# A change to a kernel

A Trainium2 kernel in Tile. Each change is traced through the code before it is run; then its result is given, and at the end why.

## The inputs

From the reference program:

~~~python
D_MODEL = 1024
BATCH = 1
SEQ = 1024
DEPTH = 2
CHUNK = 64
Q_BLOCK = 128
N_MIXERS = 2
N_HEADS = 16
HEAD_DIM = 64
D_ATT = N_HEADS * HEAD_DIM
SSM_GROUP = 16
D_SSM = D_MODEL
N_GROUPS = D_SSM // SSM_GROUP
STATE = 64
_FF_RAW = -(-8 * D_MODEL // 3)
D_FF = -(-_FF_RAW // 256) * 256
N_FOX = (DEPTH + 1) // 2
N_S5 = DEPTH // 2
EPS = 1e-6
DT_MIN = 1e-3
DT_MAX = 1e-1
kernel_name = 'hybrid_fox_s5_sandwich_trunk'
~~~

The reference program's inputs, by name, type and shape:

~~~text
x: float32 [1, 1024, 1024]
fox_w_in: float32 [1, 1024, 4112]
fox_b_f: float32 [1, 16]
fox_q_gain: float32 [1, 64]
fox_k_gain: float32 [1, 64]
fox_w_out: float32 [1, 1024, 1024]
s5_w_in: float32 [1, 1024, 1024]
s5_log_dt: float32 [1, 64]
s5_lam_re: float32 [1, 64, 64]
s5_lam_im: float32 [1, 64, 64]
s5_b_re: float32 [1, 64, 64, 16]
s5_b_im: float32 [1, 64, 64, 16]
s5_c_re: float32 [1, 64, 16, 64]
s5_c_im: float32 [1, 64, 16, 64]
s5_d: float32 [1, 1024]
s5_w_glu: float32 [1, 1024, 1024]
s5_w_out: float32 [1, 1024, 1024]
mix_pre_gain: float32 [2, 1024]
mix_post_gain: float32 [2, 1024]
ffn_pre_gain: float32 [2, 1024]
ffn_post_gain: float32 [2, 1024]
ffn_w_gate: float32 [2, 1024, 2816]
ffn_w_up: float32 [2, 1024, 2816]
ffn_w_down: float32 [2, 2816, 1024]
~~~

## The kernel

This version passes the check below. Parts that the changes do not touch are left out, as marked.

~~~python
import math
from contextlib import ExitStack, nullcontext
import concourse.bass as bass
import concourse.tile as tile
from concourse import mybir
from concourse.masks import make_identity
from concourse._compat import with_exitstack
F32 = mybir.dt.float32
F32R = mybir.dt.float32r
AF = mybir.ActivationFunctionType
ALU = mybir.AluOpType
P = 128
D = 1024
NT = 8
NH = 16
HD = 64
FF = 2816
NF = FF // P
EPS = 1e-6
NEG = -1e30
NPG = 38
LNEXP = 'natural_log_exp_and_others'
MAGIC = 1.5 * 2.0 ** 23
PROJ = (0, 1)
AHEAD = 30
GP = 0
AX = 1.0
LAG = 8
PTB = (2,)
PVB = (3,)
def f32(ap):
    return ap.bitcast(F32)
class Rings:
    def __init__(self, tc, pool, n):
        self.pool, self.n, self.uid, self.r = pool, n, 0, {}
    def set(self, **rings):
        for k, v in rings.items():
            self.r[k] = [list(v), 0]
    def widen(self, ring, pg):
        l, k = self.r[ring][0], self.r[ring][1] % len(self.r[ring][0])
        self.set(**{ring: l[k:k + 1] + [pg] + l[k + 1:] + l[:k]})
    def __call__(self, ring, shape=(P, D), dt=F32):
        r = self.r[ring]
        pg = r[0][r[1] % len(r[0])]
        r[1] += 1
        self.uid += 1
        return self.pool.tile(list(shape), dt, tag=f"p{pg}", name=f"{ring}_{self.uid}")
class Half:
    def __init__(self, parts, hf):
        self.t, self.c = parts, slice(hf * 512, hf * 512 + 512)
    def __getitem__(self, i):
        return self.t[i[1] // 4][:, i[1] % 4, self.c]
class Operands:
    def __init__(self, T):
        self.T, self.F = T, {}
        self.tiles = {n: T.hp.tile([P, 2, 4, 512], F32R, tag="H", name=T.nm(n)) for n in ("B11", "B21", "B22", "T1")}
    def hold(self, n, i):
        if (n, i) not in self.F:
            self.F[n, i] = self.T.R("hold", (P, 4, 256))
        return self.F[n, i]
    def split(self, n, c, src):
        nc, t = self.T.nc, self.tiles[n]
        nc.scalar.copy(t[:, 0, :, c], src)
        nc.vector.tensor_sub(t[:, 1, :, c], src, f32(t[:, 0, :, c]))
    def put(self, xn, tb, banks):
        T, nc = self.T, self.T.nc
        V = nc.vector
        c, h, ch = slice(tb % 4 * P, tb % 4 * P + P), tb % 4 // 2, slice(tb % 2 * P, tb % 2 * P + P)
        ps = []
        for k0 in (0, 4):
# ... lines 71 to 84 left out
    def late(self, n):
        V, F = self.T.nc.vector, self.F
        pages = [[self.T.R("ops", (P, 2, 512), F32R) for _ in range(2)] for _ in range(2)]
        self.tiles[n] = pages
        for h in range(2):
# ... lines 90 to 94 left out
            for kh in range(2):
                s, c = src[:, 2 * kh:2 * kh + 2], slice(h * 256, h * 256 + 256)
                hi, lo = pages[0][kh][:, :, c], pages[1][kh][:, :, c]
                self.T.nc.scalar.copy(hi, s)
                V.tensor_sub(lo, s, f32(hi))
    def __call__(self, n, k):
        t = self.tiles[n]
        if isinstance(t, list):
            return t[0][k // 2][:, k % 2], t[1][k // 2][:, k % 2]
        return t[:, 0, k], t[:, 1, k]
def weave(*streams):
    st = [[g, 0.0, max(t, 1e-6)] for g, t in streams]
    while st:
        s = min(st, key=lambda e: e[1] / e[2])
        try:
            s[1] += next(s[0])
        except StopIteration:
            st.remove(s)
def run(g):
    for _ in g:
        pass
def chain(*gs):
    for g in gs:
        yield from g
class Trunk:
    def __init__(self, ctx, tc, A, out):
        self.tc, self.nc, self.A, self.out = tc, tc.nc, A, out
        nc = self.nc
        mk = lambda name, bufs, **k: ctx.enter_context(tc.tile_pool(name=name, bufs=bufs, **k))
        self.cst = mk("cst", 1)
        self.hp = mk("hp", 4)
        self.pp = mk("pp", 1)
        self.sm = mk("sm", 4)
        self.sq = mk("sq", 1)
        self.ps = mk("ps", 1, space=bass.MemoryType.PSUM).tile([P, 8 * 512], F32, name="ps")
        self.nS, self.slots = 0, (0, 2)
        self.dr = mk("dr", 1, space=bass.MemoryType.DRAM)
        self.uid = 0
        self.R = Rings(tc, self.pp, NPG)
        self.R.set(raw=[0, 1, 2], wh=[3, 4], wl=[5, 6])
        self.B = {}
        c = self.cst
        self.ident = c.tile([P, P], F32, name="ident")
        make_identity(nc, self.ident)
        nc.scalar.preload_act_table_set("sqrt_and_others")
        self.eps = c.tile([P, 1], F32, name="eps")
        nc.vector.memset(self.eps, EPS)
        self.one = c.tile([P, 1], F32, name="one")
        nc.vector.memset(self.one, 1.0)
        self.lsub, self.proj = nc.vector, PROJ
        self.W, self.loaded, self.cut, self.taken, self.done = [], [], [], 0, {None}
    def nm(self, s):
        self.uid += 1
        return f"{s}{self.uid}"
    def S(self, name, shape=(P, D)):
        self.nS += 1
        return self.bank(self.slots[self.nS % len(self.slots)], 2, shape)
    def bank(self, i, n, shape):
        m = 1
        for x in shape[1:]:
            m *= x
        ps = self.ps[:, i * 512:i * 512 + m]
        if len(shape) == 3:
            ps = ps.rearrange("p (a b) -> p a b", b=shape[2])
        elif len(shape) == 4:
            ps = ps.rearrange("p (a b c) -> p a b c", b=shape[2], c=shape[3])
        return ps
    def pb(self, ring, shape=(P, 512)):
        r = self.B.setdefault(ring, [0])
        bank = ring[r[0] % len(ring)]
        r[0] += 1
        return self.bank(4 + bank, 1, shape)
    def small(self, name, shape=(P, 1)):
        return self.sm.tile(list(shape), F32, tag=name, name=self.nm(name))
    def dram(self, name, shape):
        return self.dr.tile(list(shape), F32, tag=name, name=name)
    def bcast(self, v, n, parts=P):
        return bass.AP(tensor=v.tensor, offset=v.offset, ap=[[0, parts], [1, n]])
    def plan(self, *items):
        self.W += items
    def _load(self, i):
        if i < len(self.W) and i == len(self.loaded) and self.W[i][3] in self.done:
            src, shape = self.W[i][:2]
            raw = self.R(self.W[i][5] if len(self.W[i]) > 5 else "raw", shape)
            self.sp = self.nc.sync.dma_start(raw, src)
            self.loaded.append(raw)
    def _cut(self, i):
        if i < len(self.W) and i == len(self.cut) and self.W[i][4] in self.done:
            self._load(i)
            src, shape, rings = self.W[i][:3]
            raw = self.loaded[i]
            if rings is None:
                self.cut.append(raw)
                return
            if callable(rings):
                self.cut.append(rings(raw))
            else:
                h, l = self.R(rings[0], shape, F32R), self.R(rings[1], shape, F32R)
                self.split(h, l, raw)
                self.cut.append((h, l))
            self._load(i + 1)
            self._load(i + 2)
    def split(self, h, l, src):
        with self.tc.high_priority(-100):
            self.nc.scalar.copy(h, src)
            self.lsub.tensor_sub(l, src, f32(h))
    def take(self, ahead=1):
        i = self.taken
        self.taken += 1
        for j in range(i, i + 1 + ahead):
            self._cut(j)
        return self.cut[i]
    def cols(self, W, col):
        return (W[:, col:col + P].rearrange("(k p) n -> p k n", p=P), (P, 8, P), ("wh", "wl"), None, None)
    def rows(self, W, row, rings):
        return (W[row:row + P, :], (P, D), rings, None, None)
    def mm3(self, ps, lh, ll, rh, rl, start, stop):
        mm = self.nc.tensor.matmul
        mm(ps, lh, rh, start=start, stop=False)
        mm(ps, lh, rl, start=False, stop=False)
        mm(ps, ll, rh, start=False, stop=stop)
    def fm(self, ps, w, hT, half, step=4):
        wh, wl = w
        h, l = hT[half]
        for k in range(8):
            self.mm3(ps, wh[:, k, :], wl[:, k, :], h[:, k, :], l[:, k, :], k == 0, k == 7)
            if k % step == step - 1:
                yield 0.65 * step
    def new_hT(self):
        return [tuple(self.hp.tile([P, 8, 512], F32R, tag="H", name=self.nm("hT")) for _ in range(2))
                for _ in range(2)]
    def rstd(self, src, junk, part=None, out=None):
        nc = self.nc
        V = nc.vector
        ss = self.small("ss")
        s = slice(0 if part is None else 512, D)
        nc.scalar.activation(junk[:, s], src[:, s], AF.Square, accum_out=ss)
        if part is not None:
# ... lines 233 to 235 left out
        v, t, rr = self.small("vv"), self.small("tt"), self.small("rr") if out is None else out
        V.tensor_scalar(v, ss, -0.5 / D, -0.5 * EPS, op0=ALU.mult, op1=ALU.add)
        V.reciprocal(rr, rt)
        V.scalar_tensor_tensor(t, rr, v, rr, op0=ALU.mult, op1=ALU.mult)
        V.scalar_tensor_tensor(rr, t, 1.5, rr, op0=ALU.add, op1=ALU.mult)
        return rr
    def norm(self, src, gain, out, pool=False):
        nc = self.nc
        rr = self.rstd(src, out)
        if pool:
            nc.gpsimd.tensor_mul(out, src, gain)
            self.poolop = nc.gpsimd.tensor_scalar(out, out, rr, 1.0, op0=ALU.mult, op1=ALU.mult)
        else:
            nc.vector.scalar_tensor_tensor(out, src, rr, gain, op0=ALU.mult, op1=ALU.mult)
    def to_fm(self, xn, hl, banks):
        nc = self.nc
        for k0 in (0, 4):
            ps = self.pb(banks, (P, 4, P))
            for k in range(4):
                nc.tensor.transpose(ps[:, k, :], xn[:, (k0 + k) * P:(k0 + k + 1) * P], self.ident)
            h, l = hl(k0)
            nc.scalar.copy(h, ps)
            nc.vector.tensor_sub(l, ps, f32(h))
    def hT_dst(self, hT, tb):
        h, l = hT[tb // 4]
        c = (tb % 4) * P
        return lambda k0: (h[:, k0:k0 + 4, c:c + P], l[:, k0:k0 + 4, c:c + P])
    def gain(self, ring, v):
        g = self.R(ring)
        self.nc.sync.dma_start(g, self.bcast(v, D))
        return g
    def fox_setup(self):
        nc, A, c = self.nc, self.A, self.cst
        self.bones = c.tile([P, P], F32R, name="bones")
# ... lines 270 to 272 left out
        self.cmask = c.tile([P, P], F32, name="cmask")
# ... lines 274 to 277 left out
        for nm_, s in (("fox_q_gain", HD ** -0.5), ("fox_k_gain", 1.0)):
            t = c.tile([P, 1], F32, name=nm_ + "c")
# ... lines 280 to 285 left out
        self.bf = c.tile([NH, 1], F32, name="bf")
# ... lines 287 to 289 left out
        raw = self.R("wr", (P, 8, NH))
# ... lines 291 to 296 left out
        nc, R = self.nc, self.R
# ... lines 298 to 300 left out
        for hf in range(2):
# ... lines 302 to 313 left out
    def forget_sum(self):
        nc = self.nc
        z, t1, ones = self.fgt
        nc.scalar.activation(t1, z, AF.Abs)
        nc.scalar.activation(t1, t1, AF.Exp, scale=-1.0)
        nc.scalar.activation(t1, t1, AF.Ln, bias=self.one[0:NH])
        nc.vector.tensor_scalar_mul(z, z, -1.0)
        nc.vector.scalar_tensor_tensor(t1, z, 0.0, t1, op0=ALU.max, op1=ALU.add)
        nc.vector.tensor_tensor_scan(z, ones, t1, 0.0, op0=ALU.mult, op1=ALU.add)
        nc.sync.dma_start(self.negc, z)
    def qk_proj(self, w, hT, hf, st):
        nc = self.nc
        if "p" not in st:
            st["p"] = [self.R(f"p{i}", dt=F32R) for i in st["pages"]]
        ps = self.pb(self.proj)
        yield from self.fm(ps, w, hT, hf)
        X, Y = st[hf] = self.R("pt", (P, 2, 512)), self.R("pt", (P, 2, 512), F32R)
        with self.tc.high_priority(AHEAD):
            nc.scalar.activation(X[:, 0], ps, AF.Square)
            nc.vector.tensor_copy(X[:, 1], ps)
        nc.scalar.copy(Y[:, 0], X[:, 0])
        nc.vector.tensor_sub(Y[:, 1], X[:, 0], f32(Y[:, 0]))
    def qk_norm(self, which, hf, st):
        nc = self.nc
        X, Y = st[hf]
        p2 = self.pb(self.proj)
# ... lines 340 to 365 left out
        def tr(hf):
            p2 = self.pb(self.proj, (P, 4, 2, HD))
            for i in range(4):
                tb = hf * 4 + i
                nc.tensor.transpose(p2[:, i].rearrange("p a b -> p (a b)"), vf[:, tb * P:tb * P + P], self.ident)
            nc.scalar.copy(vt[hf][:, :, :, 0:HD], p2)
            nc.vector.tensor_sub(vt[hf][:, :, :, HD:P], p2, f32(vt[hf][:, :, :, 0:HD]))
        for hf in range(2):
# ... lines 374 to 425 left out
        for hf in range(2):
# ... lines 427 to 442 left out
        def load_bias(h):
            An[h] = self.R("An")
            nc.sync.dma_start(An[h], self.bcast(self.negc[h:h + 1, :], D))
# ... lines 446 to 524 left out
        self.R.set(pt=list(range(25, 29)))
        att = self.attend(c, o)
        held = [next(att)]
        def until(hp):
            while held and held[0][1] <= hp:
                yield held[0][0]
                held.clear()
                for x in att:
                    held.append(x)
                    break
# ... lines 535 to 544 left out
    def pre_out(self, n):
        self.wo_pre = []
        for _ in range(n):
            self.wo_pre.append(self.take())
            yield 2.0
    def out_proj(self, xload, gpost, gpre, x_d, order=range(8), ops=None):
        nc, R = self.nc, self.R
# ... lines 552 to 557 left out
        def after(tb, ps):
            x, y = R("x"), R("y")
            nc.sync.dma_start(x, xload(tb))
            self.norm(ps, g1, y)
            nc.vector.tensor_add(x, x, y)
            nc.sync.dma_start(x_d[:, tb, :], x)
            y = R("y")
            self.norm(x, g2, y)
            return y
        def turn(t, y):
            if ops:
                ops.put(y, t, (0, 1, 2, 3))
            else:
                self.to_fm(y, self.hT_dst(hT, t), (0, 1, 2, 3))
        pend = []
        for tb in order:
# ... lines 574 to 584 left out
    def ffn_plan(self, i, g_d, extra=()):
        A = self.A
# ... lines 587 to 594 left out
        def rows(r):
            return (Wd[r * P:r * P + P, :], (P, D), None, None, None)
        def sums(first, second):
            def cut(raw):
                b = self.cut[-1]
                t, h, l = self.R("t"), self.R("wdh", sh, F32R), self.R("wdl", sh, F32R)
                if second:
                    V.tensor_sub(t[:, hi], b[:, hi], b[:, lo])
                    V.tensor_sub(t[:, lo], raw[:, hi], t[:, hi])
                    V.tensor_sub(t[:, hi], raw[:, lo], t[:, lo])
                else:
                    V.tensor_sub(t[:, lo], raw, b[:, hi])
                    V.tensor_sub(t[:, hi], b[:, hi], b[:, lo])
                self.split(h, l, t.rearrange("p (a c) -> p a c", a=2))
                return h, l
            return cut
        def ga(x, k0=None):
            src = g_d[x][k0].rearrange("p (a c) -> p a c", a=2) if x < 3 else g_d[3][k0:min(k0 + 2, n)].rearrange("k p c -> p k c")
            m = src.shape[1]
            self.plan((src, (P, m, 512), ("gh", "gl"), None, None, "gr"))
# ... lines 615 to 627 left out
    def gate_up(self, B, g_d, beside=iter(()), when=lambda p, s: False):
        nc, R = self.nc, self.R
        V = nc.vector
        n = NF // 2
        raws, S, E, Z, U = {}, {}, {}, {}, {}
        def load(p, m):
            if p < n:
                raws[p, m] = [self.take(0) for _ in range(2)]
        def split(ring, names, key, src):
            if ring == "a2":
                t = R("a2", (P, 2, 4, P), F32R)
                h, l = t[:, 0], t[:, 1]
            else:
                h, l = R("ah", (P, 8, P), F32R), R("al", (P, 8, P), F32R)
            nc.scalar.copy(h, src)
            V.tensor_sub(l, src, f32(h))
            for i, x in enumerate(names):
                s = slice(4 * i, 4 * i + 4)
                E[key + (x,)] = h[:, s], l[:, s]
        def e1(p, m):
            split("a", ("A11", "A12"), (p, m), raws[p, m][0])
        def sa(p, m):
            r1, r2 = raws[p, m]
            t = S[p, m] = R("S", (P, 8, P))
            V.tensor_add(t[:, 0:4], r2[:, 0:4], r2[:, 4:8])
            V.tensor_sub(t[:, 4:8], t[:, 0:4], r1[:, 0:4])
            split("a", ("S1", "S2"), (p, m), t)
        def sb(p, m):
            t, r2 = raws[p, m]
            V.tensor_sub(t[:, 0:4], t[:, 0:4], r2[:, 0:4])
            V.tensor_sub(t[:, 4:8], t[:, 4:8], S.pop((p, m))[:, 4:8])
            split("a", ("S3", "S4"), (p, m), t)
        def e4(p, m):
            split("a2", ("A22",), (p, m), raws.pop((p, m))[1][:, 4:8])
        def mm(p, m, a, b, bank, start):
            h, l = E.pop((p, m, a))
            for k in range(4):
                bh, bl = B(b, k)
                for i, (x, y) in enumerate(((h, bh), (h, bl), (l, bh))):
                    nc.tensor.matmul(bank, x[:, k], y, start=start and k == i == 0, stop=True, skip_group_check=True)
# ... lines 668 to 679 left out
        for p in range(n):
            bank = {(x, m): self.bank(i + m, 1, (P, 512)) for x, i in (("X", p % 2 * 2), ("Y", 4), ("Z", 6)) for m in (0, 1)}
            z = [[R(r) for _ in range(2)] for r in ("s", "up")]
            def silu(m, x, src=None):
                if not m:
                    nc.scalar.activation(x, x if src is None else src, AF.Silu)
            def times(i, c, by=None):
                s, u = z[0][i][:, c], z[1][i][:, c]
                V.tensor_mul(s, s, u if by is None else by)
            for s in range(14):
# ... lines 690 to 692 left out
                X, Y, Q = (bank[i, m] for i in "XYZ")
# ... lines 694 to 742 left out
    def down(self, finish, begin=lambda tb, m: None, beside=iter(()), steps=((),) * 4, extra=0, last=3):
        nc, R = self.nc, self.R
        V = nc.vector
        n = NF // 2
        lo, hi = slice(0, 512), slice(512, 1024)
        m = {tb: R("m") for tb in (4, 5, 6, 7, 0, 1, 2, 3)}
        X, Y = ([self.bank(2 * tb + i, 1, (P, 512)) for tb in range(4)] for i in (0, 1))
        def mm(bank, g, w, j, tb, start):
            t = slice(tb * P, tb * P + P)
            for i, (x, y) in enumerate(((g[0], w[0]), (g[0], w[1]), (g[1], w[0]))):
                nc.tensor.matmul(bank, x[:, j, t], y[:, j], start=start and i == 0, stop=True, skip_group_check=True)
        for ph in range(3):
            for p in range(n):
                g = self.take()
                if ph:
                    self.take()
                w = self.take()
                for tb in range(4):
                    mm(X[tb], g, w, 0, tb, p == ph == 0)
                    mm(Y[tb], g, w, 1, tb, p == 0)
                if ph == 2 and p < extra:
                    self.take()
                if p in steps[ph]:
                    next(beside, None)
            with self.tc.high_priority(AHEAD):
                for tb in range(4):
                    a, b = m[tb], m[4 + tb]
                    if ph == 0:
                        nc.scalar.copy(a[:, lo], X[tb])
                        V.tensor_add(a[:, lo], a[:, lo], Y[tb])
                    elif ph == 1:
                        nc.scalar.copy(a[:, hi], X[tb])
                        V.tensor_copy(b[:, lo], Y[tb])
                    else:
                        nc.scalar.copy(b[:, hi], Y[tb])
                        V.tensor_add(b[:, lo], b[:, lo], X[tb])
                        V.tensor_add(b[:, hi], b[:, hi], X[tb])
        for tb in range(4, 8):
            finish(tb, m[tb])
        js = list(range((n + 1) // 2))
        for i, grp in enumerate([[j] for j in js[:-last]] + [js[-last:]]):
            ops = [(self.take(), self.take()) for j in grp]
            if i in steps[3]:
                next(beside, None)
            for tb in range(4):
                for j, (g, w) in zip(grp, ops):
                    for k in range(min(2, n - 2 * j)):
                        mm(Y[tb], g, w, k, tb, False)
                if len(grp) > 1:
                    with self.tc.high_priority(AHEAD):
                        V.tensor_add(m[tb][:, hi], m[tb][:, hi], Y[tb])
                    finish(tb, m[tb])
            if i == 0:
                for tb in range(4):
                    begin(tb, m[tb])
        run(beside)
    def exp(self, x, out, tmp):
        V = self.nc.vector
# ... lines 801 to 816 left out
    def s5_small(self):
        nc, A, c, R = self.nc, self.A, self.cst, self.R
        V = nc.vector
# ... lines 820 to 822 left out
        def tmp2():
            cnt[0] += 1
            return rw[:, cnt[0] - 1, 0:2]
# ... lines 826 to 840 left out
        def tmp():
            used[0] += 1
            return w[:, used[0] - 1]
        L = [tmp() for _ in range(4)]
# ... lines 845 to 852 left out
        m8 = self.m8 = c.tile([P, 32], F32, name="m8")
# ... lines 854 to 857 left out
        hpi = c.tile([P, 1], F32, name="hpi")
# ... lines 859 to 892 left out
        def powers(X, top):
            n = 1
            while n < top:
                c_ = min(n, top - n)
                self.cmul(X[:, 0, n + 1:n + 1 + c_], X[:, 1, n + 1:n + 1 + c_], X[:, 0, 1:1 + c_], X[:, 1, 1:1 + c_],
                          X[:, 0, n:n + 1].to_broadcast([P, c_, 32]), X[:, 1, n:n + 1].to_broadcast([P, c_, 32]),
                          kk[:, 0, :c_], kk[:, 1, :c_])
                n += c_
# ... lines 901 to 906 left out
        z = self.z = c.tile([P, 2, 32], F32, name="z5")
# ... lines 908 to 920 left out
    def cmul(self, ore, oim, xr, xi, yr, yi, k1, k2):
        tt = self.nc.vector.tensor_tensor
        tt(k1, xr, yr, op=ALU.mult)
        tt(k2, xi, yi, op=ALU.mult)
        tt(ore, k1, k2, op=ALU.subtract)
        tt(k1, xr, yi, op=ALU.mult)
        tt(k2, xi, yr, op=ALU.mult)
        tt(oim, k1, k2, op=ALU.add)
    def s5_params(self):
        nc, A, R = self.nc, self.A, self.R
# ... lines 931 to 935 left out
        nc.vector.tensor_scalar_mul(braw[:, 1], braw[:, 1], -1.0)
        self.bb = R("bb", (P, 2, 32, 16))
        zr, zi = (self.z[:, i, :, None].to_broadcast([P, 32, 16]) for i in range(2))
        self.cmul(self.bb[:, 0], self.bb[:, 1], braw[:, 0], braw[:, 1], zr, zi, kk[:, 0], kk[:, 1])
        craw = [R(f"s5w{i}", (P, 8, 2, HD)) for i in range(2)]
        for i, k in enumerate(("s5_c_re", "s5_c_im")):
            for d in range(2):
                nc.sync.dma_start(craw[i][:, :, d], A[k][0].rearrange("(t g) c p -> (g c) t p", g=8))
        self.cc = R("cc", (P, 2, 32, 16))
        for i in range(2):
            yield
# ... lines 947 to 949 left out
            for d in range(2):
                r = slice(d * 64, d * 64 + 64)
                nc.scalar.copy(self.cc[r, i].rearrange("p (t a) c -> p t a c", t=8),
                               ps[r].rearrange("p t (a b c) -> p t a b c", b=2, c=16)[:, :, :, d])
        yield
        self.T_d, self.rot_d, self.cp_d = (self.dram(n, [8, P, D]) for n in ("T_d", "rot_d", "cp_d"))
        self.KT_d = self.dram("KT_d", [8, 16, D])
        sh, G = (P, 4, 8, 16), nc.gpsimd
        half = [slice(i * 64, i * 64 + 64) for i in range(2)]
        def finish(ch, bp):
            ps = self.S("psT", (P, 4, 2, P))
            for q in range(4):
                for i in range(2):
                    nc.tensor.transpose(ps[:, q, i], bp[:, i, q].rearrange("p j c -> p (j c)"), self.ident)
            T = R("s5w1", (P, D))
            nc.scalar.copy(T, ps.rearrange("p a b c -> p (a b c)"))
            nc.sync.dma_start(self.T_d[ch], T)
        bp = None
        for ch in range(8):
            if ch:
                finish(ch - 1, bp)
            pr = slice(4 * ch, 4 * ch + 4)
            cp, kg = R("s5w0", (P, 4, 2, 8, 16)), R("s5w1", (P, 2, 4, 8, 16))
            for i, op in enumerate((ALU.add, ALU.subtract)):
                G.tensor_tensor(kg[:, 0], self.coef(self.cc, i, pr), self.pwr(0, 0, pr), op=ALU.mult)
                G.tensor_tensor(kg[:, 1], self.coef(self.cc, 1 - i, pr), self.pwr(1, 0, pr), op=ALU.mult)
                for gi in range(2):
                    nc.scalar.copy(self.bs[half[i], :, gi], self.bb[half[gi], i, pr])
                    G.tensor_tensor(cp[half[i], :, gi], kg[half[gi], 0], kg[half[gi], 1], op=op)
            cp = cp.rearrange("p q g t c -> p q g (t c)")
            dd = self.dd
            v = A["s5_d"][0]
# ... lines 982 to 984 left out
            yield
            with self.tc.issue_after(self.sp.ins):
                nc.sync.dma_start(self.cp_d[ch], cp.rearrange("p q g n -> p (q g n)"))
            pk = self.S("psK", (P, 4, P))
            for q in range(4):
                for gi in range(2):
                    nc.tensor.matmul(pk[gi * 64:gi * 64 + 16, q], self.bs[:, q, gi], cp[:, q, gi], start=True, stop=True)
            KT = R("s5w1", (16, 4, 2, P))
            for gi in range(2):
                nc.scalar.copy(KT[:, :, gi], pk[gi * 64:gi * 64 + 16])
            KT = KT.rearrange("p q g n -> p (q g) n")
            G.tensor_add(KT[:, :, 0:16], KT[:, :, 0:16], dd)
            nc.sync.dma_start(self.KT_d[ch], KT.rearrange("p g n -> p (g n)"))
            bp, k = R("s5w0", (P, 2, 4, 8, 16)), R("s5w1", (P, 2, 4, 8, 16))
            self.prod(G, bp[:, 0], self.coef(self.bb, 0, pr), self.pwr(0, 1, pr), self.coef(self.bb, 1, pr),
                      self.pwr(1, 1, pr), ALU.subtract, k[:, 0])
            self.prod(G, bp[:, 1], self.coef(self.bb, 0, pr), self.pwr(1, 1, pr), self.coef(self.bb, 1, pr),
                      self.pwr(0, 1, pr), ALU.add, k[:, 1])
            yield
        finish(7, bp)
    def s5_rot(self):
        R, sh, V = self.R, (P, 4, 8, 16), self.nc.vector
        for ch in range(8):
            pr = slice(4 * ch, 4 * ch + 4)
            rot, k = R("s5w0", sh[:1] + (2,) + sh[1:]), R("s5w1", sh[:1] + (2,) + sh[1:])
            def e1(i):
                return self.R1[:, i, :, pr].rearrange("p n a -> p a n")[:, :, None, :].to_broadcast(sh)
            def e2(i):
                return self.R2[:, i, :, pr].rearrange("p n a -> p a n")[:, :, :, None].to_broadcast(sh)
            self.prod(V, rot[:, 0], e1(0), e2(0), e1(1), e2(1), ALU.subtract, k[:, 0])
            self.prod(V, rot[:, 1], e1(0), e2(1), e1(1), e2(0), ALU.add, k[:, 1])
            yield
            with self.tc.issue_after(self.sp.ins):
                self.nc.sync.dma_start(self.rot_d[ch], rot.rearrange("p i a b c -> p (i a b c)"))
    def pwr(self, i, o, pr):
        return self.pw[:, i, o:o + 8, pr].rearrange("p n a -> p a n")[:, :, :, None].to_broadcast((P, 4, 8, 16))
    def coef(self, X, i, pr):
        return X[:, i, pr, None, :].to_broadcast((P, 4, 8, 16))
    def prod(self, eng, out, x1, y1, x2, y2, op, k):
        eng.tensor_tensor(out, x1, y1, op=ALU.mult)
        eng.tensor_tensor(k, x2, y2, op=ALU.mult)
        eng.tensor_tensor(out, out, k, op=op)
    def s5_tables(self, ch):
        R, dma = self.R, self.nc.sync.dma_start
        T, rot = R("T", (P, 4, 2, P)), R("rot", (P, 2, 4, P))
        dma(T.rearrange("p a b c -> p (a b c)"), self.T_d[ch])
        dma(rot.rearrange("p a b c -> p (a b c)"), self.rot_d[ch])
        self.tab[ch] = [T, rot]
        yield
        cp = R("cp", (P, 4, 2, P))
        dma(cp.rearrange("p a b c -> p (a b c)"), self.cp_d[ch])
        self.tab[ch].append(cp)
        if ch < 3:
            self.M.append(R("M", (P, 8, P)))
            self.nc.gpsimd.memset(self.M[ch], 0.0)
        M, KT = self.M[ch % 3], self.KT_d[ch].rearrange("p (g n) -> p g n", n=P)
        for j in range(8):
            s = 7 - j
            dma(M[j * 16:j * 16 + 16, :, s * 16:], KT[:, :, 0:P - s * 16])
    def s5_states(self, ch):
        nc, R = self.nc, self.R
        V = nc.vector
        T, rot = self.tab[ch][:2]
        cs, sn = rot[:, 0], rot[:, 1]
        ps = self.S("psu", (P, 8, P))
        with self.in_turn():
# ... lines 1051 to 1055 left out
        E = [self.pb((0, 1), (P, 4, P)) for _ in range(2)]
        with self.in_turn():
            for q in range(4):
                for gi in range(2):
                    r = slice(gi * 64, gi * 64 + 64)
                    for i in range(2):
                        self.pe = nc.tensor.matmul(E[i][r, q], T[:, q, i, r], u[:, 2 * q + gi], start=True, stop=True)
        yield 3.4
        Z, k = R("Z", (P, 2, 4, P)), R("k", (P, 2, 4, P))
# ... lines 1065 to 1076 left out
        S = R("S5", (P, 4, 2, P))
        V.memset(S[:, :, :, 0:1], 0.0)
        a, b_ = slice(0, P - 1), slice(1, P)
        for i, op in enumerate((ALU.subtract, ALU.add)):
            W = R("W", (P, 2, 4, P))
            V.tensor_mul(W[:, 0, :, a], cs[:, :, a], k[:, i, :, a])
            V.tensor_mul(W[:, 1, :, a], sn[:, :, a], k[:, 1 - i, :, a])
            for gi in range(2):
                r, r2 = slice(i * 64, i * 64 + 64), slice(gi * 64, gi * 64 + 64)
                nc.gpsimd.tensor_tensor(S[r, :, gi, b_], W[r2, 0, :, a], W[r2, 1, :, a], op=op)
        self.st[ch] = u, S
        yield 0.1
    def in_turn(self):
        return self.tc.issue_after(self.pe.ins) if self.pe else nullcontext()
    def s5_out(self, ch, yT):
        nc, R = self.nc, self.R
        cp, M = self.tab[ch][2], self.M[ch % 3]
        u, S = self.st[ch]
        Y = R("Y", (P, 8, P))
        py = [self.pb((2, 3), (P, 4, P)) for _ in range(2)]
        for gi in range(2):
            with self.in_turn():
                for q in range(4):
                    nc.tensor.matmul(py[gi][:, q], u[:, 2 * q + gi], M[:, 2 * q + gi], start=True, stop=False)
                    self.pe = nc.tensor.matmul(py[gi][:, q], S[:, q, gi], cp[:, q, gi], start=False, stop=True)
            nc.scalar.activation(Y.rearrange("p t (q g c) -> p g q t c", g=2, c=16)[:, gi],
                                 py[gi].rearrange("p q (t c) -> p q t c", c=16), AF.Gelu_apprx_tanh)
            yield 2.6
        yield 0.1
        ps = self.S("psY", (P, 8, P))
        with self.in_turn():
            for t in range(8):
                self.pe = nc.tensor.transpose(ps[:, t], Y[:, t], self.ident)
        for hf in range(2):
            h, l = yT[hf]
            src = ps[:, hf * 4:hf * 4 + 4].rearrange("p a b -> p (a b)")
            nc.scalar.copy(h[:, ch], src)
            self.last = nc.vector.tensor_sub(l[:, ch], src, f32(h[:, ch]))
        yield 0.9
    def s5_w_in_cut(self, k):
        def cut(raw):
            if k == 0:
                self.wi5 = self.new_hT()
            for hf in range(2):
                h, l = self.wi5[hf]
                s = raw[:, hf * 512:hf * 512 + 512]
                self.nc.scalar.copy(h[:, k], s)
                self.nc.gpsimd.tensor_sub(l[:, k], s, f32(h[:, k]))
        return cut
    def s5_in(self, tb, x, rr):
        nc = self.nc
        h, l = self.R("ih", (P, 8, P), F32R), self.R("il", (P, 8, P), F32R)
        for k0 in (0, 4):
            ps = self.pb((0, 1, 2, 3), (P, 4, P))
            for k in range(4):
                nc.tensor.transpose(ps[:, k], x[:, (k0 + k) * P:(k0 + k + 1) * P], self.ident)
            for k in range(4):
                g = self.g5[:, k0 + k:k0 + k + 1]
                nc.scalar.activation(h[:, k0 + k], ps[:, k], AF.Copy, scale=g)
            for k in range(4):
                g = self.g5[:, k0 + k:k0 + k + 1]
                nc.vector.scalar_tensor_tensor(l[:, k0 + k], ps[:, k], g, f32(h[:, k0 + k]), op0=ALU.mult,
                                               op1=ALU.subtract)
        for hf in range(2):
            wh, wl = self.wi5[hf]
            pu = self.bank(2 * hf + tb % 2, 1, (P, 512))
            for k in range(8):
                self.mm3(pu, h[:, k], l[:, k], wh[:, k], wl[:, k], k == 0, k == 7)
            for c in range(4):
                u, p = self.U[4 * hf + c][:, :, 7 - tb], pu[:, c * P:c * P + P].rearrange("p (g c) -> p g c", c=16)
                if c % 2:
                    nc.scalar.activation(u, p, AF.Copy, scale=rr)
                else:
                    nc.vector.tensor_scalar_mul(u, p, rr)
            yield
    def s5_mix(self, fill):
        parts = [], []
        yT = [tuple(Half(p, hf) for p in parts) for hf in range(2)]
        st = {ch: self.s5_states(ch) for ch in range(2)}
        self.slots = (0,)
        def step(d, ch, n=1):
            for _ in range(n):
                if ch in d:
                    next(d[ch], None)
        tab = {ch: self.s5_tables(ch) for ch in range(1, 8)}
        def fills(n):
            for _ in range(n):
                next(fill, None)
        step(st, 0, 3)
        fills(1)
        step(tab, 1)
        fills(1)
        step(tab, 1)
        step(st, 0, 8)
        step(st, 1, 2)
        for ch in range(8):
            if ch in (0, 2):
                for p in parts:
                    p.append(self.hp.tile([P, 4, D], F32R, tag="H", name=self.nm("yT")))
            out = self.s5_out(ch, yT)
            step(st, ch + 1)
            if ch == 7:
                with self.in_turn():
                    next(gl)
            if ch == 0:
                fills(1)
                step(tab, 2)
                fills(1)
                step(tab, 2)
            next(out)
            if ch == 2:
                run(fill)
                self.slots = (0, 2)
            if ch + 2 < 8:
                st[ch + 2] = self.s5_states(ch + 2)
                step(st, ch + 2)
            next(out)
            step(tab, ch + 3)
            step(st, ch + 1)
            if ch == 1:
                fills(2)
            if ch == 2:
                self.R.set(raw=[23, 24])
                self.done.add("glu")
                self._load(self.taken)
                self._load(self.taken + 1)
            if ch == 5:
                gl = self.glu_start(yT)
                next(gl)
            step(st, ch + 2)
            step(st, ch + 1)
            next(out, None)
            next(out, None)
            step(tab, ch + 3)
        return yT
    def glu_start(self, yT):
        self.R.set(wh=[19, 20], wl=[21, 22])
        self.glu0 = {}
        def start(f, ps):
            w = self.take(1 - f)
            self.glu0[f] = [(p, self.fm(p, w, yT, hf, 2)) for hf, p in enumerate(ps)]
            for _ in range(2):
                for p, g in self.glu0[f]:
                    next(g)
        ps = self.S("pglu", (P, 2, 512))
        self.slots = (2 - self.slots[self.nS % 2],)
        start(0, [ps[:, 0], ps[:, 1]])
        yield
        for p, g in self.glu0[0]:
            next(g)
        start(1, [self.pb((0, 1)) for _ in range(2)])
        yield
    def glu(self, yT, gs_d):
        nc, R = self.nc, self.R
        self.slots = (0, 2)
        R.set(wh=[4, 3], wl=[6, 5])
        self.wo_pre = []
        for f in range(8):
            w = self.take() if f not in self.glu0 else None
            gt = R("gt" if f < 7 else "gtk")
            if f >= 1:
                self.wo_pre.append(self.take())
            for hf in range(2):
                s = slice(hf * 512, hf * 512 + 512)
                ps, g = self.glu0[f][hf] if f in self.glu0 else (self.pb((0, 1, 2, 3)), None)
                run(g or self.fm(ps, w, yT, hf))
                sg = R("sg5", (P, 512))
                nc.scalar.activation(sg, ps, AF.Sigmoid)
                h, l = yT[hf]
                with self.tc.issue_after(self.last.ins):
                    nc.vector.tensor_add(gt[:, s], f32(h[:, f]), f32(l[:, f]))
                nc.vector.tensor_mul(gt[:, s], gt[:, s], sg)
            if f < 7:
                nc.sync.dma_start(gs_d[f * P:f * P + P, :], gt)
                if f == 6:
                    self.done.add("gs6")
            else:
                self.lastk = gt.rearrange("p (a b) -> p a b", b=P)
        self.done.add("gs")
@with_exitstack
def trunk(ctx: ExitStack, tc: tile.TileContext, A, out):
    T = Trunk(ctx, tc, A, out)
    nc, R = T.nc, T.R
# ... lines 1260 to 1264 left out
    def wo(W, k):
        return T.rows(W, k * P, ("woh", "wol"))
    def act_plan(src, name, order=range(8)):
        def cut(tb):
            def f(raw):
                h, l = R("wh", (P, 8, P), F32R), R("wl", (P, 8, P), F32R)
                T.split(h[:, 0:7], l[:, 0:7], raw)
                T.split(h[:, 7], l[:, 7], T.lastk[:, tb])
                return h, l
            return f
        return [(src[0:7 * P, tb * P:tb * P + P].rearrange("(k p) n -> p k n", p=P), (P, 7, P), cut(tb), name + "6",
                  name) for tb in order]
    for hp in range(8):
        if hp == 0:
            T.plan(*(T.cols(Wi, j * D) for j in range(3)))
        it = [[T.cols(Wi, j * D + (hp + 1) * P) for j in (1, 0, 2)]] if hp < 7 else []
        if hp:
            it.insert(GP, [T.cols(Wi, 3 * D + (hp - 1) * P)])
        for x in it:
            T.plan(*x)
    turns = (0, 4, 1, 5, 2, 6, 3, 7)
    act = act_plan(og_d, "og", turns)
    wos = [wo(A["fox_w_out"][0], k) for k in range(8)]
    T.plan(*wos[:4], T.cols(Wi, 3 * D + 7 * P), act[0], *wos[4:], *act[1:])
    g_d = [[T.dram(f"g{i}{x}_d", [NF // 2, P, D if x < 3 else 512]) for x in range(4)] for i in range(2)]
    T.ffn_plan(0, g_d[0], [T.rows(A["s5_w_in"][0], k * P, T.s5_w_in_cut(k)) for k in range(8)])
    for f in range(8):
        T.plan(T.cols(A["s5_w_glu"][0], f * P)[:3] + (("glu",) * 2 if f == 0 else (None,) * 2))
        if f >= 1:
            T.plan(wo(A["s5_w_out"][0], f - 1))
    act = act_plan(gs_d, "gs", turns)
    T.plan(act[0], wo(A["s5_w_out"][0], 7), *act[1:])
    T.ffn_plan(1, g_d[1])
    OUTR = dict(woh=rg(7, 15), wol=rg(15, 23), x=[23, 24], y=[25, 26, 27], gn=[28, 29, 30])
    OUT0 = dict(x=[23, 24], y=[25, 26, 27],
                gn=[21, 22], ogk=[32])
    R.set(pw=[29], R1=[30], R2=[31], s5t0=[34], s5t1=[32], s5t2=[33], s5w0=[28], s5w1=[32], fx=[4, 17], fj=[6],
          ih=[7, 13, 14, 17, 27, 19, 21, 23], il=[10, 16, 15, 18, 3, 20, 22, 24], U=[8, 9, 11, 12, 0, 1, 2, 5], bb=[34],
          cc=[33], cp=[34, 13, 17], T=[33, 7, 14], M=[30, 16, 18], rot=[29, 10, 15], u=[25, 8, 9], Z=[4], k=[6],
          S5=[26, 11, 3], Y=[27], W=[28, 32], gt=[31, 32], sg5=[33], gtk=[34])
    R.set(**{f"p{i}": [i] for i in [*range(7, 15), 35]}, vt=rg(15, 19), pth=rg(19, 22), ptl=rg(22, 25), pt=rg(25, 29) + [23, 24], An=[29, 30], Pt=[31, 32],
          o=[33, 34], x=[15, 16, 17, 18, 22, 13], y=[30, 12, 14], gn=[33], wf=[34], wr=[32], fg=[19, 20, 21])
    x0 = A["x"][0]
    hT = T.new_hT()
    g0 = []
    def first_norm(tbs, banks):
        for tb in tbs:
            T.norm(xs[tb], g0[0], ys[tb], tb % 2 == 1)
            T.to_fm(ys[tb], T.hT_dst(hT, tb), banks)
            yield 1.0
    xs, ys = {}, {}
    for tb in range(8):
        xs[tb], ys[tb] = R("x"), R("y")
        nc.sync.dma_start(xs[tb], x0[tb * P:tb * P + P, :])
        if tb == 0:
            g0.append(T.gain("gn", A["mix_pre_gain"][0]))
        if tb == 3:
            T._load(0)
            T._load(1)
    T.fox_setup()
    run(first_norm(range(0, 4), (0, 1, 2, 3)))
    T.fox(hT, og_d, first_norm(range(4, 8), (2, 3)), OUT0)
    xr = x0.rearrange("(p b) d -> p b d", b=8)
    R.set(hold=[28, 30, 31, 34, 36, 37], t1=[20])
    B = T.out_proj(lambda tb: xr[:, tb, :], A["mix_post_gain"][0], A["ffn_pre_gain"][0], x1_d, turns, Operands(T))
    orr = out[0].rearrange("(p b) d -> p b d", b=8)
    gp = []
    ys = {}
    def fin0(tb, m):
        if not gp:
            gp.append(T.gain("s", A["ffn_post_gain"][0]))
        x = R("fx")
        nc.sync.dma_start(x, x1_d[:, tb, :])
        rr = T.rstd(m, R("fj"))
        nc.vector.scalar_tensor_tensor(m, m, rr, gp[0], op0=ALU.mult, op1=ALU.mult)
        nc.vector.tensor_add(m, x, m)
        nc.sync.dma_start(x2_d[:, tb, :], m)
        ys[tb] = m, T.rstd(m, R("fj"), out=T.rr5[:, tb:tb + 1])
    R.widen("raw", 14)
    R.set(ops=rg(7, 14) + [19] + rg(15, 19), ah=[3, 4, 20], al=[5, 6, 21], a2=[36, 37], S=[23, 24], s=[25, 26, 27],
          up=[22, 35], gr=[7, 8])
    T.slots = (4,)
    first = {0: (8, 10, 12), 1: (5, 6, 8, 9, 10, 12)}
    T.gate_up(B, g_d[0], T.s5_params(), lambda p, s: s in first.get(p, (5, 12)))
    T.slots = (0, 2)
    R.set(t=[15, 16], gh=[9, 37, 3], gl=[10, 36, 18], wdh=[11, 12, 35], wdl=[13, 5, 29], m=rg(19, 27), s=[27])
    T.down(fin0, beside=T.s5_rot(), steps=((0, 1, 3, 4, 6, 7), (), (2, 5, 8), ()), extra=8)
    T.U = [R("U", (P, 8, 8, 16)) for _ in range(8)]
    T.tab, T.st, T.M, T.pe = {}, {}, [], None
    ins = [T.s5_in(tb, *ys[tb]) for tb in (4, 5, 6, 7, 0, 1, 2, 3)]
    run(T.s5_tables(0))
    for tb in range(8):
        next(ins[tb])
        if tb >= LAG:
            next(ins[tb - LAG])
    yT = T.s5_mix(next(i) for i in ins[8 - LAG:])
    R.set(raw=[0, 1, 2], **OUTR)
    T.glu(yT, gs_d)
    R.set(hold=[31, 32, 33, 35, 36, 37], t1=[30])
    B = T.out_proj(lambda tb: x2_d[:, tb, :], A["mix_post_gain"][1], A["ffn_pre_gain"][1], x3_d, turns, Operands(T))
    R.widen("raw", 14)
    R.set(ops=rg(7, 14) + [19] + rg(15, 19), ah=[3, 4, 20], al=[5, 6, 21], a2=[22, 28], S=[23, 24, 25], s=[26, 27, 29],
          up=[30, 34, 31], gr=[32, 33])
    T.gate_up(B, g_d[1])
    R.set(t=[15, 16], gh=[35, 36, 37], gl=[7, 8, 9], wdh=rg(10, 13) + [17],
          wdl=[13, 18, 21, 34], m=rg(22, 30), x=[3, 4, 20, 19], y=[5, 6], y4=[5, 6, 15, 16], j=[31], s=[30])
    gp1, part = [], {}
    def begin1(tb, m):
        y, sp = R("y4"), T.sq.tile([P, 1], F32, tag=f"sq{tb}", name=T.nm("sq"))
        nc.gpsimd.tensor_mul(y[:, 0:512], m[:, 0:512], gp1[0][:, 0:512])
        nc.scalar.activation(R("j")[:, 0:512], m[:, 0:512], AF.Square, accum_out=sp)
        x = R("x")
        nc.sync.dma_start(x, x3_d[:, tb, :])
        part[tb] = x, y, sp
    def fin1(tb, m):
        if not gp1:
            gp1.append(T.gain("s", A["ffn_post_gain"][1]))
        x, y, sp = part.get(tb) or (R("x"), R("y"), None)
        if sp is None:
            nc.sync.dma_start(x, x3_d[:, tb, :])
        c = slice(0 if sp is None else 512, D)
        (nc.vector if tb == 3 else nc.gpsimd).tensor_mul(y[:, c], m[:, c], gp1[0][:, c])
        rr = T.rstd(m, R("j"), sp)
        for s in (slice(0, 512), slice(512, D)) if tb == 3 else (slice(0, D),):
            nc.vector.scalar_tensor_tensor(x[:, s], y[:, s], rr, x[:, s], op0=ALU.mult, op1=ALU.add)
            nc.sync.dma_start(orr[:, tb, s], x[:, s])
    T.down(fin1, begin1)
_INS = ['x', 'fox_w_in', 'fox_b_f', 'fox_q_gain', 'fox_k_gain', 'fox_w_out', 's5_w_in', 's5_log_dt', 's5_lam_re',
        's5_lam_im', 's5_b_re', 's5_b_im', 's5_c_re', 's5_c_im', 's5_d', 's5_w_glu', 's5_w_out', 'mix_pre_gain',
        'mix_post_gain', 'ffn_pre_gain', 'ffn_post_gain', 'ffn_w_gate', 'ffn_w_up', 'ffn_w_down']
_OUTS = [((1, 1024, 1024), 'float32')]
def kernel(**inputs):
# ... lines 1397 to 1403 left out
    for name in _INS:
        a = _np.ascontiguousarray(inputs[name])
        arrays[f"in_{name}_dram"] = a
        args[name] = nc.dram_tensor(f"in_{name}_dram", a.shape, _mybir.dt.from_np(a.dtype), kind="ExternalInput").ap()
    outs = []
    for i, (shape, dtype) in enumerate(_OUTS):
        dt = _mybir.dt.from_np(_np.dtype(dtype))
        outs.append(nc.dram_tensor(f"out_{i}_dram", shape, dt, kind="ExternalOutput").ap())
# ... lines 1412 to 1416 left out
~~~

## The check

Each version is built for the chip and then run in the instruction-level simulator with its race detector on. The run must end, and the outputs must be finite and agree with the reference within bounds. A version can fail by a data race, a semaphore race, a deadlock, NaN or inf, wrong values, a read of memory that it has not written, or a refusal by the build. The simulator fills memory that was never written with NaN and refuses most reads of bytes that still belong to an earlier tile. Tile gives a tile its slot at its first write; tiles of one tag take their slots in the order in which the code first writes them, while other ready work may be reordered; a deadlock over slots is found when the kernel is built.

## Change 1, to the kernel above

~~~diff
--- before.py
+++ after.py
@@ -25,7 +25,6 @@
 AHEAD = 30
 GP = 0
 AX = 1.0
-LAG = 8
 PTB = (2,)
 PVB = (3,)
 def f32(ap):
@@ -1123,7 +1122,7 @@
                 self.nc.scalar.copy(h[:, k], s)
                 self.nc.gpsimd.tensor_sub(l[:, k], s, f32(h[:, k]))
         return cut
-    def s5_in(self, tb, x, rr):
+    def s5_in(self, tb, x, rr, cuts):
         nc = self.nc
         h, l = self.R("ih", (P, 8, P), F32R), self.R("il", (P, 8, P), F32R)
         for k0 in (0, 4):
@@ -1137,13 +1136,14 @@
                 g = self.g5[:, k0 + k:k0 + k + 1]
                 nc.vector.scalar_tensor_tensor(l[:, k0 + k], ps[:, k], g, f32(h[:, k0 + k]), op0=ALU.mult,
                                                op1=ALU.subtract)
-        for hf in range(2):
-            wh, wl = self.wi5[hf]
-            pu = self.bank(2 * hf + tb % 2, 1, (P, 512))
+        for a, b in zip(cuts, cuts[1:]):
+            wh, wl = self.wi5[a // 512]
+            s = slice(a % 512, a % 512 + b - a)
+            pu = self.bank(2 * (a > 0) + tb % 2, 1, (P, b - a))
             for k in range(8):
-                self.mm3(pu, h[:, k], l[:, k], wh[:, k], wl[:, k], k == 0, k == 7)
-            for c in range(4):
-                u, p = self.U[4 * hf + c][:, :, 7 - tb], pu[:, c * P:c * P + P].rearrange("p (g c) -> p g c", c=16)
+                self.mm3(pu, h[:, k], l[:, k], wh[:, k, s], wl[:, k, s], k == 0, k == 7)
+            for c in range(a // P, b // P):
+                u, p = self.U[c][:, :, 7 - tb], pu[:, c * P - a:c * P - a + P].rearrange("p (g c) -> p g c", c=16)
                 if c % 2:
                     nc.scalar.activation(u, p, AF.Copy, scale=rr)
                 else:
@@ -1165,8 +1165,9 @@
         step(st, 0, 3)
         fills(1)
         step(tab, 1)
-        fills(1)
+        fills(2)
         step(tab, 1)
+        fills(2)
         step(st, 0, 8)
         step(st, 1, 2)
         for ch in range(8):
@@ -1185,6 +1186,8 @@
                 step(tab, 2)
             next(out)
             if ch == 2:
+                fills(2)
+            if ch == 4:
                 run(fill)
                 self.slots = (0, 2)
             if ch + 2 < 8:
@@ -1193,10 +1196,10 @@
             next(out)
             step(tab, ch + 3)
             step(st, ch + 1)
-            if ch == 1:
-                fills(2)
+            if ch in (1, 2, 3):
+                fills((3, 1, 2)[ch - 1])
             if ch == 2:
-                self.R.set(raw=[23, 24])
+                self.R.set(raw=[15, 12])
                 self.done.add("glu")
                 self._load(self.taken)
                 self._load(self.taken + 1)
@@ -1299,9 +1302,9 @@
     OUT0 = dict(x=[23, 24], y=[25, 26, 27],
                 gn=[21, 22], ogk=[32])
     R.set(pw=[29], R1=[30], R2=[31], s5t0=[34], s5t1=[32], s5t2=[33], s5w0=[28], s5w1=[32], fx=[4, 17], fj=[6],
-          ih=[7, 13, 14, 17, 27, 19, 21, 23], il=[10, 16, 15, 18, 3, 20, 22, 24], U=[8, 9, 11, 12, 0, 1, 2, 5], bb=[34],
-          cc=[33], cp=[34, 13, 17], T=[33, 7, 14], M=[30, 16, 18], rot=[29, 10, 15], u=[25, 8, 9], Z=[4], k=[6],
-          S5=[26, 11, 3], Y=[27], W=[28, 32], gt=[31, 32], sg5=[33], gtk=[34])
+          ih=[7, 13, 14, 17, 27, 19, 21, 23], il=[16, 10, 18, 15, 3, 20, 22, 24], U=[8, 9, 11, 12, 0, 1, 2, 5], bb=[34],
+          cc=[33], cp=[34, 37, 14], T=[33, 35, 13], M=[30, 16, 18], rot=[29, 36, 10], u=[25, 8, 9], Z=[4], k=[6],
+          S5=[26, 11, 17], Y=[7], W=[28, 32], gt=[31, 32], sg5=[33], gtk=[34])
     R.set(**{f"p{i}": [i] for i in [*range(7, 15), 35]}, vt=rg(15, 19), pth=rg(19, 22), ptl=rg(22, 25), pt=rg(25, 29) + [23, 24], An=[29, 30], Pt=[31, 32],
           o=[33, 34], x=[15, 16, 17, 18, 22, 13], y=[30, 12, 14], gn=[33], wf=[34], wr=[32], fg=[19, 20, 21])
     x0 = A["x"][0]
@@ -1351,13 +1354,11 @@
     T.down(fin0, beside=T.s5_rot(), steps=((0, 1, 3, 4, 6, 7), (), (2, 5, 8), ()), extra=8)
     T.U = [R("U", (P, 8, 8, 16)) for _ in range(8)]
     T.tab, T.st, T.M, T.pe = {}, {}, [], None
-    ins = [T.s5_in(tb, *ys[tb]) for tb in (4, 5, 6, 7, 0, 1, 2, 3)]
+    ins = {tb: T.s5_in(tb, *ys[tb], (0, 512, 1024) if tb > 3 else (0, 256, 512, 768, 1024)) for tb in range(8)}
     run(T.s5_tables(0))
-    for tb in range(8):
+    for tb in (4, 5, 6, 7, 0, 1, 2, 3):
         next(ins[tb])
-        if tb >= LAG:
-            next(ins[tb - LAG])
-    yT = T.s5_mix(next(i) for i in ins[8 - LAG:])
+    yT = T.s5_mix(next(ins[tb]) for tb in (4, 0, 1, 2, 3, 5, 6, 7, 0, 1, 2, 3, 0, 1, 2, 3))
     R.set(raw=[0, 1, 2], **OUTR)
     T.glu(yT, gs_d)
     R.set(hold=[31, 32, 33, 35, 36, 37], t1=[30])
~~~

### Trace

1. Diff, hunk by hunk.
   - The constant `LAG = 8` goes.
   - `s5_in` takes `cuts`. Each piece takes columns `s` of `wi5` and PSUM bank `2 * (a > 0) + tb % 2`, and it writes `U[a//128 .. b//128 - 1]`.
   - `s5_mix` moves the `fills` calls. `run(fill)` and `slots = (0, 2)` move from ch 2 to ch 4.
   - `raw` becomes `[15, 12]` instead of `[23, 24]`.
   - The rings `il`, `cp`, `T`, `rot`, `S5` and `Y` get other pages.
   - The trunk makes `ins` a dict and passes a 16-entry fill order.

2. Do the generator counts match? For tb 4 to 7 the cuts give 2 yields, and for tb 0 to 3 they give 4. The first pass uses one yield each, leaving 4 + 12 = 16. The tuple names 4, 5, 6, 7 once and 0 to 3 three times, which is 16. No `StopIteration` escapes.

3. Is every `U[c]` complete before `s5_states(c)` reads it?
   - The first pass fills U0 and U1 for all tb, and U2 and U3 for tb 4 to 7.
   - Fills 1 to 5 run before the loop (tb 4, 0, 1, 2, 3), which completes U2 and U3. `st[2]` is first stepped in ch 0 and `st[3]` in ch 1.
   - Ch 0 takes fills 6 and 7 (tb 5, 6). Ch 1 takes 8 to 10 (tb 7, 0, 1). Ch 2 takes 11 and 12 (tb 2, 3) just before `st[ch + 2]`, so U4 and U5 are complete when `st[4]` starts.
   - The end of ch 2 takes fill 13, ch 3 takes 14 and 15, and `run(fill)` in ch 4 takes 16, before `st[6]` is created. U6 and U7 are complete there.
   - All reads follow all writes in code order.

4. PSUM. A 256-column piece holds 256 fp32, or 1 KiB, inside one 2 KiB bank. Index `c * P - a` runs 0 and 128 for a quarter, and 0 to 384 for a half. Pieces with a > 0 use banks 2 and 3, while `S` with `slots = (0,)` stays on banks 0 and 1 until `run(fill)` has finished. `glu_start` at ch 5 still finds two slots in `self.slots[self.nS % 2]`. Each piece starts its own group with `k == 0`, after the readers of the preceding group on that bank in traced order. No fault here.

5. Operand pages in order tb 4, 5, 6, 7, 0, 1, 2, 3: `ih` is 7, 13, 14, 17, 27, 19, 21, 23 and `il` is 16, 10, 18, 15, 3, 20, 22, 24. Last reads come at fills 1, 6, 7, 8, 13, 14, 15, 16 in that order.

6. Tables against those pages. Table 1 takes 35, 36, 37 and M page 16 after fill 1, where tb 4 ends. Table 2 takes T 13 and rot 10 after fill 6 (tb 5), then cp 14 and M 18 after fill 7 (tb 6). Table 3 returns to 33, 29 and 34, whose chunk 0 readers have been traced by each step. These close on the order of `step(tab, 2)` and `fills(1)`.

7. `Y=[7]`: page 7 was `ih` of tb 4, last read at fill 1, before the first `next(out)`. `S5` page 17 was `ih` of tb 7, last read at fill 8. Some lines of `s5_states` are left out, so the exact step at which S of chunk 2 is written is not fixed. Could it deadlock if it is traced before fill 8? The tb 7 matmuls read only `ih`, `il` and `wi5`, write bank 3, and do not sit under `in_turn`, so they do not depend on that S and can be issued first. No cycle.

8. `raw=[15, 12]` at the end of ch 2. Page 15 was `il` of tb 7, finished at fill 8. Page 12 is U3, read by `s5_states(3)`, begun in ch 1. The first use of both pages is sound.

9. Who uses these two pages later? Write g for the index of the first glu weight. The plan order is g = glu 0, g+1 = glu 1, g+2 = `wo` row 0, g+3 = glu 2. In ch 2, `_load(self.taken)` puts g on page 15, and the next `_load` puts g+1 on page 12.

10. At ch 5, `start(0, ...)` calls `take(1)`.
    - `_cut(g)` splits page 15 into `wh` 19 and `wl` 21, and its `self._load(i + 2)` loads g+2, `wo` row 0. The ring counter is 2, so `r[0][2 % 2]` is page 15 again.
    - `_cut(g+1)` splits page 12 and loads g+3 onto page 12.
    - At ch 7, `take(0)` finds g+1 already cut and does nothing. `taken` is now g+2.

11. After `s5_mix`, `R.set(raw=[0, 1, 2], **OUTR)` sets `woh=rg(7, 15)` and `wol=rg(15, 23)` with counters 0. (The definition of `rg` is left out; its uses such as `rg(7, 14) + [19]` show a list of pages starting at the first argument.) The already loaded `wo` row 0 stays on page 15.

12. In `glu`, f = 0 takes nothing. At f = 1, `self.wo_pre.append(self.take())` reaches `_cut(g+2)` with rings `("woh", "wol")`: h is page 7 and l is page 15. `split` runs `nc.scalar.copy(h, src)`, then `self.lsub.tensor_sub(l, src, f32(h))`. Here `src` is the raw tile on tag `p15`, and `l` is a new tile on the same tag.

13. Can both share the page? The pool is `mk("pp", 1)`, one slot per tag. `l` receives its slot at its first write, which is this very `tensor_sub`. The slot is free only when the raw tile's accesses are over, and this same `tensor_sub` is the last of them. The instruction waits for its own completion, and no reordering breaks that. With the old pages the raw tile would lie on 23, outside `wol` 15 to 22, so only the new choice makes the cycle.

14. Remaining places: page 12 holds g+3, cut into `wh=[4, 3]` and `wl=[6, 5]`, with no overlap. `wh` 19, 20 and `wl` 21, 22 at ch 5 follow fills 14 and 15. These hold.

15. Weighing: fill order, PSUM and table pages all close. The certain fault is the `wo` row 0 raw tile on page 15 being split into a low part on page 15. It holds on every schedule and is met when slots are assigned, so a deadlock over tag `p15` is forecast at build, before any value is computed.

Verdict before the run: it deadlocks (chance of passing: 3 in 100).

### Result

The version deadlocked.

~~~text
DeadlockException: Deadlock detected!
Tile wol_1490_14615 (needed by I-14617, InstTensorTensor from kernel.py::199) is waiting for a slot of tag 'p15' of pool 'pp' (bufs=1); all of that tag's slots are held by raw_1471_14393.
Tile x_1575_15355 (needed by I-15357, InstDMACopy from kernel.py::559) is waiting for a slot of tag 'p23' of pool 'pp' (bufs=1); all of that tag's slots are held by x_1559_15150.
Tile x_1581_15455 (needed by I-15457, InstDMACopy from kernel.py::559) is waiting for a slot of tag 'p24' of pool 'pp' (bufs=1); all of that tag's slots are held by x_1567_15252.
Tile raw_1612_15902 (needed by I-15903, InstDMACopy from kernel.py::178) is waiting for a slot of tag 'p14' of pool 'pp' (bufs=1); all of that tag's slots are held by woh_1551_15084.
Tile wh_1562_15180 (needed by I-15184, InstTensorCopy from kernel.py::198) is waiting for a slot of tag 'p4' of pool 'pp' (bufs=1); all of that tag's slots are held by wh_1548_15076.
Tile raw_1580_15391 (needed by I-15392, InstDMACopy from kernel.py::178) is waiting for a slot of tag 'p0' of pool 'pp' (bufs=1); all of that tag's slots are held by raw_1556_15096.
Tile raw_1572_15288 (needed by I-15289, InstDMACopy from kernel.py::178) is waiting for a slot of tag 'p2' of pool 'pp' (bufs=1); all of that tag's slots are held by raw_1553_15088.
Tile wh_1570_15282 (needed by I-15284, InstTensorCopy from kernel.py::198) is waiting for a slot of tag 'p3' of pool 'pp' (bufs=1); all of that tag's slots are held by wh_1554_15090.
Tile raw_1586_15491 (needed by I-15492, InstDMACopy from kernel.py::178) is waiting for a slot of tag 'p1' of pool 'pp' (bufs=1); all of that tag's slots are held by raw_1564_15186.
If the tiles on a line above must be live at the same time, raise bufs= for their tag or give some of them another tag.
  line 1413, in kernel: with _tile.TileContext(nc) as tc:
~~~

## Trying a fix

Step 13 found this fault: `wol_1490` waits for `p15` (bufs=1), held by `raw_1471`, which its own `tensor_sub` at line 199 must still read. `raw=[15, 12]` set it off. Row 0's raw tile needs a page other than 7 and 15; swapping the two supplies 12.

~~~diff
--- before.py
+++ after.py
@@ -1200,5 +1200,5 @@
                 fills((3, 1, 2)[ch - 1])
             if ch == 2:
-                self.R.set(raw=[15, 12])
+                self.R.set(raw=[12, 15])
                 self.done.add("glu")
                 self._load(self.taken)
~~~

Glu 0 and `wo` row 0 now use page 12, glu 1 and glu 2 page 15. Row 0 splits from 12 into 7 and 15. Its low part must wait for glu 2's split, traced just after it; that split writes pages 4 and 6 and needs nothing of row 0, so reordering can serve it. U3 and tb 7 leave both pages in time. A hidden later fault or that out-of-order wait is the smaller risk. Chance of passing: 86 in 100.

The patched version passed the check.

The run confirms that the swap removes the deadlock and that no second fault lay behind it in the check; the patched version was not run on a chip. It cures the fault and keeps the rest of the change. It gives up some freedom: the low part of `wo` row 0 now waits on page 15 for the split of glu 2. The pass shows that this wait can be served out of traced order. That U3 leaves page 12 in time rested on left-out lines of `s5_states`, where U3 is read; the pass bears it out for the simulator.

## Why change 1 failed

A tile gets its slot at its first write, and `pp` has one slot per tag, released only after the last access to the tile that holds it. An instruction that reads a raw tile therefore cannot be the first write of another tile on the same page. This rests on the code and on the build's slot message. Before the change, `raw=[23, 24]` kept the raw tile outside `wol` pages 15 to 22.

On a chip. The build stops while the instructions are being ordered, so no program exists and nothing reaches a chip.

The trace in hindsight. Steps 10 to 13 decided it: the ring wrap, the first `wol` page, and the slot taken at the `tensor_sub`. The recount agrees: 16 remaining yields, five fills before the loop, two in ch 0, three in ch 1, two plus one in ch 2, two in ch 3 and one in ch 4.

Step 7 rested on left-out lines of `s5_states`, and step 11 inferred `rg` from its uses; the message bears out the second. The patched version keeps the fill order, the PSUM banks, the table pages and `S5` on page 17, so its pass bears out steps 3, 4, 6 and 7 for the simulator.

To carry over. When the pages of a load ring change, run its counter through every prefetch, then check that no instruction that reads a raw tile is also the first write of another tile on the same one-slot page, including tiles of output rings set after the load.
